# A change to a kernel

A Trainium2 kernel in raw Bass. Each change is traced through the code before it is run; then its result is given, and at the end why.

## The inputs

From the reference program:

~~~python
D_MODEL = 1024
BATCH = 1
SEQ = 256
DEPTH = 1
GRID_W = 64
NA_HEADS = 8
NA_HEAD_DIM = 64
NA_ROWS = 8
NA_COLS = 16
SWA_Q_HEADS = 8
SWA_KV_HEADS = 2
SWA_HEAD_DIM = 64
SWA_WINDOW = 128
SWA_BLOCK = 128
ROPE_THETA = 10000.0
N_EXPERTS = 32
TOP_K = 4
D_FF_EXPERT = 1024
SWIGLU_LIMIT = 7.0
SWIGLU_ALPHA = 1.702
EXPERT_BLOCK = 256
RMS_EPS = 1e-5
NA_WIDTH = NA_HEADS * NA_HEAD_DIM
SWA_Q_WIDTH = SWA_Q_HEADS * SWA_HEAD_DIM
SWA_KV_WIDTH = SWA_KV_HEADS * SWA_HEAD_DIM
IN_SIZES = (NA_WIDTH, NA_WIDTH, NA_WIDTH, SWA_Q_WIDTH, SWA_KV_WIDTH, SWA_KV_WIDTH, D_MODEL, D_MODEL)
D_IN = sum(IN_SIZES)
IN_SPLITS = tuple(int(v) for v in np.cumsum(IN_SIZES)[:-1])
kernel_name = 'hybrid_natten_swa_moe_encoder'
_drawn_inputs = setup_inputs
def setup_inputs(seed: int = 0) -> dict:
    key = jax.random.key(seed)
    ks = jax.random.split(key, 18)
    f32 = jnp.float32
    def nrm(k, shape, scale):
        return jax.random.normal(k, shape, f32) * scale
    return {
        'x': nrm(ks[0], (BATCH, SEQ, D_MODEL), 1.0),
        'norm1_g': 1.0 + nrm(ks[1], (DEPTH, D_MODEL), 0.02),
        'w_in': nrm(ks[2], (DEPTH, D_MODEL, D_IN), D_MODEL ** -0.5),
        'b_in': nrm(ks[3], (DEPTH, D_IN), 0.02),
        'na_rpb': nrm(ks[4], (DEPTH, NA_HEADS, 2 * NA_ROWS - 1, 2 * NA_COLS - 1), 0.5),
        'swa_sinks': nrm(ks[5], (DEPTH, SWA_Q_HEADS), 1.0),
        'w_up_a': nrm(ks[6], (DEPTH, NA_WIDTH, D_MODEL), NA_WIDTH ** -0.5),
        'w_up_b': nrm(ks[7], (DEPTH, SWA_Q_WIDTH, D_MODEL), SWA_Q_WIDTH ** -0.5),
        'w_out': nrm(ks[8], (DEPTH, D_MODEL, D_MODEL), D_MODEL ** -0.5),
        'norm2_g': 1.0 + nrm(ks[9], (DEPTH, D_MODEL), 0.02),
        'w_router': nrm(ks[10], (DEPTH, D_MODEL, N_EXPERTS), D_MODEL ** -0.5),
        'b_router': nrm(ks[11], (DEPTH, N_EXPERTS), 0.01),
        'w1': nrm(ks[12], (DEPTH, N_EXPERTS, D_MODEL, 2 * D_FF_EXPERT), D_MODEL ** -0.5),
        'b1': nrm(ks[13], (DEPTH, N_EXPERTS, 2 * D_FF_EXPERT), 0.02),
        'w2': nrm(ks[14], (DEPTH, N_EXPERTS, D_FF_EXPERT, D_MODEL), D_FF_EXPERT ** -0.5),
        'b2': nrm(ks[15], (DEPTH, N_EXPERTS, D_MODEL), 0.02),
        'final_g': 1.0 + nrm(ks[16], (D_MODEL,), 0.02),
    }
def setup_inputs(seed=0):
    import zlib
    import numpy as np
    out = dict(_drawn_inputs(seed))
    spreads = {}
    factors = {'swa_sinks': 64.0,
     'b1': 14.988,
     'b2': 17.365,
     'final_g': 23.39,
     'norm1_g': 3.84,
     'norm2_g': 4.646,
     'b_router': 5.13}
    for name, (base, spread) in spreads.items():
        noise = np.random.default_rng([zlib.crc32(name.encode()), seed]).standard_normal(out[name].shape)
        drawn = base * np.exp(spread * noise) if base else spread * noise
        out[name] = __import__('jax').numpy.asarray(drawn.astype(out[name].dtype))
    for name, factor in factors.items():
        out[name] = (out[name] * factor).astype(out[name].dtype)
    return out
~~~

## The kernel

This version passes the check below. Parts that the changes do not touch are left out, as marked.

~~~python
from contextlib import ExitStack
import numpy as np
import concourse.bass as bass
from concourse import mybir
F32 = mybir.dt.float32
BF16 = mybir.dt.bfloat16
I32 = mybir.dt.int32
ALU = mybir.AluOpType
ACT = mybir.ActivationFunctionType
AX = mybir.AxisListType
P = 128
D = 1024
T = 256
MT = T // P
KD = D // P
GRID_W, ROWS, NA_ROWS, NA_COLS = 64, 4, 8, 16
HEADS, DH = 8, 64
NA_W = HEADS * DH
KV_HEADS = 2
WINDOW = 128
THETA = 10000.0
E, TOPK, FF = 32, 4, 1024
LIMIT, ALPHA, EPS = 7.0, 1.702, 1e-5
D_IN = 3 * NA_W + NA_W + 2 * KV_HEADS * DH + 2 * D
SCALE = DH ** -0.5
CW = 256
SLOT_F = 2048
SLOTS = 12
N_IN = D_IN // CW
N_UP = 4
# ... lines 31 to 40 stand in the diff
OVER_MAX = T * TOPK // (CAP + 1)
NBC = E + OVER
DR = 6
# ... lines 44 to 47 left out
_W_KEPT = [("ident", P), ("before", P), ("slot", P), ("over", OVER), ("expert", 1), ("groups", PARTS * E), ("fold", E)]
_W_ATTN = [("rot", P), ("dup", 2 * P), ("dup_rot", 2 * P), ("cos", T), ("sin", T), ("na_mask", GRID_W),
           ("swa_mask", MT * T)]
KEPT_W, ATTN_W = (sum(w for _, w in part) for part in (_W_KEPT, _W_ATTN))
CONST = {}
# ... lines 53 to 57 left out
def shape_constants():
    c = np.zeros((P, CONST_W), np.float32)
    half = DH // 2
# ... lines 61 to 79 left out
    first = np.clip(col - NA_COLS // 2, 0, GRID_W - NA_COLS)[:, None]
# ... lines 81 to 93 left out
class Chain:
    def __init__(self, eng, sem):
        self.eng, self.sem, self.base, self.n = eng, sem, 0, 0
    def link(self, ins):
        ins.then_inc(self.sem, 1)
        self.n += 1
        self.eng.wait_ge(self.sem, self.base + self.n)
def build_block(nc, consts, vec_in, xT_in, norm1_g, w_in, b_in, na_rpb, swa_sinks, w_up_a, w_up_b, w_out,
                norm2_g, w_router, b_router, w1, b1, w2, b2, final_g, out):
    with ExitStack() as ctx:
        def sb(name, shape, dt=F32):
# ... lines 105 to 167 stand in the diff
        minus_half = sb("minus_half", [P, MT])
        ssq = sb("ssq", [P, 3, MT])
        msq = sb("msq", [P, 3, MT])
        rstd = sb("rstd", [P, 3, MT])
        mx = sb("mx", [P, 2, 2])
# ... lines 173 to 179 stand in the diff
        neg_top = sb("neg_top", [P, MT])
# ... lines 181 to 194 stand in the diff
        over = sb("over", [E, OVER])
        ctrl = sb("ctrl", [1, OVER + 1], I32)
        b1_pick = sb("b1_pick", [PARTS * E, CAP], BF16)
        bank = ctx.enter_context(nc.psum_tensor("bank", [P, 8, 512], F32))
# ... lines 199 to 202 left out
        first_landed = [sem(f"first_chunk_landed{n}") for n in range(2)]
        xg1_ready, square_done, sq_sum_ready = sem("xg1_ready"), sem("square_done"), sem("sq_sum_ready")
# ... lines 205 to 218 stand in the diff
        ones_set, ssq_act = sem("ones_set"), sem("ssq_act")
        msq_ready, rstd_ready = sem("msq_ready"), sem("rstd_ready")
        proj_read_dve, proj_read_act = sem("proj_read_dve"), sem("proj_read_act")
        masked_bias, rope_done, rope_ready = sem("masked_bias"), sem("rope_done"), sem("rope_ready")
        scores_done, max_ready, exp_ready = sem("scores_done"), sem("max_ready"), sem("exp_ready")
        prob_ready, probT_done, probT_ready = sem("prob_ready"), sem("probT_done"), sem("probT_ready")
        o_done, o_ready, sig_ready = sem("o_done"), sem("o_ready"), sem("sig_ready")
        merged_ready, out_block_done = sem("merged_ready"), sem("out_block_done")
        x2T_ready, x2_sq_ready, x2_sum_ready = sem("x2T_ready"), sem("x2_sq_ready"), sem("x2_sum_ready")
        x2_turned, x2n_ready, wr_ready, x2_ssq_done = sem("x2_turned"), sem("x2n_ready"), sem("wr_ready"), sem("x2_ssq_done")
        logT_done, logT_ready, log_done = sem("logT_done"), sem("logT_ready"), sem("log_done")
# ... lines 230 to 234 left out
        gate_ready, sigm_ready, hid_ready = sem("gate_ready"), sem("sigm_ready"), sem("hid_ready")
        hidT_done, hidT_ready = sem("hidT_done"), sem("hidT_ready")
        scatT_done, scatT_ready, down_ready, scatter_done = sem("scatT_done"), sem("scatT_ready"), sem("down_ready"), sem("scatter_done")
        y_done, out_ready, out_stored = sem("y_done"), sem("out_ready"), sem("out_stored")
        def C(name):
            at = CONST[name]
            if at.start < KEPT_W:
                return cst[:, at]
            return attn_cst[:, at.start - KEPT_W:at.stop - KEPT_W]
        def slot_of(chunk):
# ... lines 245 to 259 stand in the diff
        UNIT_C = [5, 6, 7, 8, 12, 13, 14, 15]
        TURN_C = [6, 7, 8, 9, 13, 14, 15, 16]
# ... lines 262 to 267 left out
        FIRST = [slice(0, 2), slice(2, 4), slice(4, KD)]
        BG, BU, BX, BH = 0, 1, 2, 3
        BY, LOG, LOGN, SSQ, RANK = 4, 1, 2, 0, 0
        def bcast(v, at, n):
# ... lines 272 to 276 left out
        def _(sp):
            for n, ks in enumerate(FIRST):
                cols = slice(ks.start * CW, ks.stop * CW)
                sp.dma_start(xT[:, ks, :], xT_in[:, ks, :]).then_inc(xT_landed[n], 16)
                sp.dma_start(ring[:, 0, cols], w_in[0][:, cols]).then_inc(first_landed[n] if n < 2 else landed[0], 16)
            def chunk_source(n):
                if n < N_IN:
                    return w_in[n]
                n -= N_IN
                if n < N_UP:
# ... lines 287 to 293 stand in the diff
                if n == 2:
                    sp.dma_start(attn_cst, consts[:, KEPT_W:]).then_inc(consts_landed, 16)
                    sp.dma_start(cst[:, P:], consts[:, P:KEPT_W]).then_inc(kept_consts_landed, 16)
                if n == 3:
                    sp.dma_start(tables[:], na_rpb).then_inc(bias_landed, 16)
# ... lines 299 to 334 stand in the diff
            with sp.If(n_over > 0):
# ... lines 336 to 349 stand in the diff
            pool.memset(ones[:], 1.0).then_inc(ones_set, 1)
            pool.memset(minus_half[:], -0.5).then_inc(pool_step, 1)
            pool.wait_ge(pool_step, 1)
            def power(n, tiles, count):
                pool.wait_ge(msq_ready, count)
                pool.tensor_tensor(rstd[:, n, tiles], msq[:, n, tiles], minus_half[:, tiles], ALU.pow).then_inc(rstd_ready, 1)
            power(0, slice(0, MT), 1)
            pool.wait_ge(bias_landed, 16)
            pool.wait_ge(consts_landed, 16)
            for hd in range(HEADS):
                v = na_bias[:, hd, :].rearrange("p (a c) -> p a c", c=GRID_W)
                mask = C("na_mask").rearrange("p (o c) -> p o c", o=1).to_broadcast([P, DR, GRID_W])
                pool.tensor_tensor(v, v, mask, ALU.add).then_inc(masked_bias, 1)
            pool.wait_ge(kept_consts_landed, 16)
            pool.tensor_copy(before_16[:], C("before")).then_inc(consts_16, 1)
# ... lines 365 to 369 left out
        def _(pe):
            def project_first():
# ... lines 372 to 380 left out
                last.then_inc(chunk_used, 1)
# ... lines 382 to 387 left out
            def spread_scale():
# ... lines 389 to 391 left out
                last.then_inc(scale_done, 1)
            def project(c):
# ... lines 394 to 399 left out
                pe.wait_ge(landed[slot_of(c)], landings(c))
# ... lines 401 to 422 left out
                last.then_inc(chunk_used, 1)
            def scores(u):
# ... lines 425 to 437 left out
                last.then_inc(scores_done, 1)
# ... lines 439 to 452 left out
            def attend(u):
# ... lines 454 to 457 left out
                if u:
                    pe.wait_ge(o_ready, u)
# ... lines 460 to 464 left out
                last.then_inc(o_done, 1)
            def rotate():
                pe.wait_ge(consts_landed, 16)
                pe.wait_ge(proj_read_dve, GATE_C)
                pe.wait_ge(o_ready, 4)
# ... lines 470 to 490 left out
            for n in range(N_UP):
                c, branch = N_IN + n, n % 2
                if n == 0:
                    pe.wait_ge(o_ready, 4)
                    pe.wait_ge(max_ready, UNITS)
                if n == 1:
                    pe.wait_ge(o_ready, UNITS)
                    pe.wait_ge(proj_read_act, N_IN - 2 - GATE_C)
                if n == 2:
                    pe.wait_ge(proj_read_act, N_IN - GATE_C)
                w = ring[:, slot_of(c), :].rearrange("p (k n) -> p k n", n=512)
                pe.wait_ge(landed[slot_of(c)], landings(c))
# ... lines 503 to 506 left out
                last.then_inc(chunk_used, 1)
            def out_block(b, ks):
                c = N_IN + N_UP + b // 2
                w = ring[:, slot_of(c), :].rearrange("p (k n) -> p k n", n=CW)
                if ks[0] == 0:
                    pe.wait_ge(landed[slot_of(c)], landings(c))
# ... lines 513 to 519 left out
                if ks[-1] == KD - 1:
                    last.then_inc(chunk_used if b % 2 else out_block_done, 1)
            def turn_x2(b):
# ... lines 523 to 526 left out
                if b % 4 == 3:
                    last.then_inc(x2_turned, 1)
            def router_product(half):
                pe.wait_ge(wr_ready, 1)
                pe.wait_ge(x2T_ready, 4 * half + 4)
# ... lines 532 to 536 left out
            first, second = list(range(0, 4)), list(range(4, KD))
# ... lines 538 to 547 left out
            def square_product(b):
# ... lines 549 to 552 left out
                if b == KD - 1:
                    last.then_inc(x2_ssq_done, 1)
# ... lines 555 to 559 left out
            pe.wait_ge(kept_consts_landed, 16)
# ... lines 561 to 564 left out
            last.then_inc(log_done, 1)
# ... lines 566 to 576 left out
            last.then_inc(count_done, 1)
            def gather():
# ... lines 579 to 585 stand in the diff
                    last = pe.transpose(quarter(dst)[:, j, :], src(j), C("ident"))
                last.then_inc(done, 1)
            turn_gathered = lambda: turn(BX, lambda j: xg[:, j * P:(j + 1) * P], 4, xgT_done)
            def add_b2():
                pe.wait_ge(b2_landed, 4 * 16)
                for m in range(MT):
                    for a in range(2):
                        rows = slice(E * (2 * m + a), E * (2 * m + a + 1))
                        pe.matmul(bank[:, BY + 2 * m + a, :], shareT[rows, m * P:(m + 1) * P],
                                  b2_sb[rows, a * 512:(a + 1) * 512], start=False, stop=False, skip_group_check=True)
# ... lines 596 to 617 left out
            def scatter(closes=False):
                for m in range(MT):
                    for a in range(2):
                        rows = slice(CAP * a, CAP * (a + 1))
                        last = pe.matmul(bank[:, BY + 2 * m + a, :], scatT[rows, m * P:(m + 1) * P], down_s[rows, :],
# ... lines 623 to 627 left out
            parts = [(BG, 0), (BG, 1), (BU, 0), (BU, 1)]
            LIST_K = [2, 4, 6]
            TURN_F = 4
            def add_b1(b):
                pe.wait_ge(b1_pick_ready, b + 1)
                pe.wait_ge(scatT_ready, b + 1)
# ... lines 634 to 658 stand in the diff
                pe.wait_ge(pick_ready, b + 2)
                gather()
                pe.wait_ge(hid_ready, b + 1)
                turn(BH, lambda j: hid[:, j * P:(j + 1) * P], 4, hidT_done)
                pe.wait_ge(pick_g_ready, b + 1)
                turn(BU, lambda m: pick_g[:, m, :], MT, scatT_done)
                pe.wait_ge(hidT_ready, b + 1)
# ... lines 666 to 674 stand in the diff
                        turn_gathered()
# ... lines 676 to 682 stand in the diff
            pe.sem_inc(scatT_done, 1)
# ... lines 684 to 687 left out
            pe.wait_ge(b1_split, 1)
# ... lines 689 to 704 stand in the diff
            pe.wait_ge(scatT_ready, n_over + (E + 1))
            scatter(closes=True)
        @block.vector
        def _(dve):
            ch = Chain(dve, dve_step)
            def norm1():
                dve.wait_ge(vec_landed, 16)
                for n, ks in enumerate(FIRST):
                    dve.wait_ge(xT_landed[n], 16)
                    for k in range(ks.start, ks.stop):
                        g1 = vec[:, D_IN // P + k:D_IN // P + k + 1]
                        dve.tensor_scalar(xg1[:, k, :], xT[:, k, :], g1, None, ALU.mult).then_inc(xg1_ready, 1)
                dve.wait_ge(square_done, 3)
                dve.tensor_reduce(sq_sum, square[:].rearrange("p k t -> p t k"), AX.X, ALU.add).then_inc(sq_sum_ready, 1)
                dve.wait_ge(ssq_done, 1)
                dve.tensor_scalar(msq[:, 0, :], bank[:, BQ, 0:MT], 1.0 / D, EPS, ALU.mult, ALU.add).then_inc(msq_ready, 1)
# ... lines 721 to 725 left out
                dve.wait_ge(scale_done, 1)
                dve.wait_ge(xg1_ready, KD)
                ch.link(dve.tensor_copy(kraw[:], half_(BR)[:, 0, :]))
                scale = kraw[:].rearrange("p (o t) -> p o t", o=1).to_broadcast([P, 2, T])
                for k in range(0, KD, 2):
                    dve.tensor_tensor(hT[:, k:k + 2, :], xg1[:, k:k + 2, :], scale, ALU.mult).then_inc(hT_scaled, 2)
            norm1()
            def read_projection(c):
                dve.wait_ge(chunk_used, c + 1)
# ... lines 735 to 756 left out
            def rotary():
                two = lambda n: C(n).rearrange("p (o t) -> p o t", o=1).to_broadcast([P, 2, T])
                dve.wait_ge(rope_done, 1)
                for b in range(2):
                    q = qbT[:, 2 * b:2 * b + 2, :]
                    dve.tensor_tensor(rtmp[:], half_(BT + b), two("sin"), ALU.mult)
                    ch.link(dve.tensor_tensor(q, q, two("cos"), ALU.mult))
                    ch.link(dve.tensor_tensor(q, q, rtmp[:], ALU.add))
                dve.tensor_tensor(rtmp[:], half_(BO), two("cos"), ALU.mult)
                ch.link(dve.tensor_tensor(rtmp2[:], half_(BK), two("sin"), ALU.mult))
                dve.tensor_tensor(kbT, rtmp[:], rtmp2[:], ALU.add).then_inc(rope_ready, 1)
            def softmax_front(u):
# ... lines 769 to 774 stand in the diff
                if u < 4:
                    if u == 0:
                        dve.wait_ge(masked_bias, HEADS)
                    for qt in range(MT):
                        bias = na_bias[:, 2 * pair:2 * pair + 2, (2 - 2 * qt) * GRID_W:(2 - 2 * qt + ROWS) * GRID_W]
                        last = dve.tensor_tensor(s[:, :, qt, :], bank[:, BS:BS + 2, qt * T:(qt + 1) * T], bias, ALU.add)
                else:
                    mask = C("swa_mask").rearrange("p (o t) -> p o t", o=1).to_broadcast([P, 2, MT * T])
                    last = dve.tensor_tensor(s[:].rearrange("p i m t -> p i (m t)"), bank[:, BS:BS + 2, :], mask, ALU.add)
                ch.link(last)
                ch.link(dve.tensor_reduce(mx[:], s[:], AX.X, ALU.max))
# ... lines 786 to 789 left out
                dve.tensor_scalar(neg_mx[:], mx[:], -1.0, None, ALU.mult).then_inc(max_ready, 1)
            def softmax_back(u):
# ... lines 792 to 795 left out
                ch.link(dve.reciprocal(den[:], den[:]))
                for i in range(2):
                    inv = den[:, i, :].rearrange("p (m o) -> p m o", o=1).to_broadcast([P, MT, T])
                    last = dve.tensor_tensor(s[:, i, :, :], s[:, i, :, :], inv, ALU.mult)
                last.then_inc(prob_ready, 1)
            def read_output(u):
                dve.wait_ge(o_done, u + 1)
                dve.tensor_copy(oT[:, u, :], bank[:, BO, 0:T]).then_inc(o_ready, 1)
            for c in range(N_IN):
                turned, scored = unit_at(TURN_C, c), unit_at(UNIT_C, c)
                if c == 5:
# ... lines 807 to 812 stand in the diff
                    softmax_front(scored)
                if scored is not None:
                    softmax_back(scored)
# ... lines 816 to 829 stand in the diff
            dve.wait_ge(sig_ready, 1)
            dve.wait_ge(proj_read_act, N_IN - GATE_C)
            for hf in range(2):
                ga, gb = gates[:, 4 * hf:4 * hf + 4, :], gates[:, KD + 4 * hf:KD + 4 * hf + 4, :]
                lifted = lambda b: bank[:, b:b + 2, :].rearrange("p b (a t) -> p (b a) t", t=T)
                dve.wait_ge(chunk_used, N_IN + 2 * hf + 1)
                dve.tensor_tensor(ga, ga, lifted(UPB[2 * hf]), ALU.mult)
                dve.wait_ge(chunk_used, N_IN + 2 * hf + 2)
                ch.link(dve.tensor_tensor(gb, gb, lifted(UPB[2 * hf + 1]), ALU.mult))
                dve.tensor_tensor(ga, ga, gb, ALU.add).then_inc(merged_ready, 1)
# ... lines 840 to 842 left out
            for b in range(KD):
                if b % 2:
                    dve.wait_ge(chunk_used, N_IN + N_UP + b // 2 + 1)
                else:
                    dve.wait_ge(out_block_done, b // 2 + 1)
                dve.tensor_tensor(xT[:, b, :], xT[:, b, :], half_(OUTB[b % 3])[:, 0, :], ALU.add).then_inc(x2T_ready, 1)
# ... lines 849 to 853 left out
            dve.tensor_copy(logT[:], bank[:, LOG, 0:T]).then_inc(logT_ready, 1)
            dve.wait_ge(x2_ssq_done, 1)
            dve.tensor_scalar(msq[:, 1, :], bank[:, SSQ, 0:MT], 1.0 / D, EPS, ALU.mult, ALU.add).then_inc(msq_ready, 1)
            dve.wait_ge(rstd_ready, 2)
            dve.wait_ge(log_done, 1)
            for m in range(MT):
                last = dve.scalar_tensor_tensor(out=logit[:, m, :], in0=bank[:, LOGN, m * E:(m + 1) * E],
                                                scalar=rstd[:, 1, m:m + 1], in1=br_b[:], op0=ALU.mult, op1=ALU.add)
            ch.link(last)
            for m in range(MT):
                last = dve.max(top8[:, m, :], logit[:, m, :])
            ch.link(last)
            dve.tensor_scalar(neg_top[:], top8[:, :, 0], -1.0, None, ALU.mult).then_inc(top_ready, 1)
            fourth = top8[:, :, TOPK - 1:TOPK].to_broadcast([P, MT, E])
            dve.tensor_tensor(equal[:], logit[:], fourth, ALU.is_equal)
            ch.link(dve.tensor_tensor(above[:], logit[:], fourth, ALU.is_gt))
            ch.link(dve.tensor_reduce(n_gt[:], above[:], AX.X, ALU.add))
            for m in range(MT):
# ... lines 872 to 878 stand in the diff
            ch.link(dve.tensor_scalar(place[:, :, 0:E], chosen[:], 1.0, FAR, ALU.subtract, ALU.mult))
            dve.wait_ge(rank_done, 1)
            rank = bank[:, RANK, 0:MT * E].rearrange("p (m e) -> p m e", m=MT)
            dve.tensor_tensor(place[:, :, 0:E], rank, place[:, :, 0:E], ALU.add).then_inc(place_ready, 1)
            dve.wait_ge(place_ready, 1)
            dve.wait_ge(kept_consts_landed, 16)
            def make_pick(col):
                for m in range(MT):
                    last = dve.tensor_scalar(pick[:, m, :], C("slot")[:, 0:CAP], place[:, m, col], rstd[:, 1, m:m + 1],
                                             ALU.is_equal, ALU.mult)
                last.then_inc(pick_ready, 1)
            def make_b1_pick(col):
                dve.tensor_copy(b1_pick[:], is_exp[:, col].to_broadcast([PARTS * E, CAP])).then_inc(b1_pick_ready, 1)
# ... lines 892 to 897 left out
            def scale_gathered(b):
                dve.wait_ge(xgT_done, b + 1)
                g2 = vec[:, D_IN // P + KD:D_IN // P + 2 * KD].rearrange("p (a j) -> p j a", a=2)
                for a in range(2):
                    cols = lambda v: v.rearrange("p (j a s) -> p j a s", j=4, a=2)[:, :, a, :]
# ... lines 903 to 914 left out
            def count_blocks():
# ... lines 916 to 921 left out
                dve.tensor_tensor(extra[:, 0:1], extra[:, 1:2], extra[:, 3:4], ALU.add).then_inc(extra_ready, 1)
            def list_blocks():
# ... lines 924 to 930 left out
                dve.tensor_tensor(sel_off[:], from_j[:], over[:], ALU.mult).then_inc(tr_ready, 1)
                dve.wait_ge(tr_done, 1)
                dve.tensor_copy(shareT, bank[:, BH, 0:T])
                dve.tensor_copy(placeT, bank[0:E, BH, T:2 * T]).then_inc(tr_ready, 1)
# ... lines 935 to 945 left out
            def expert_block(b, first=False):
                one, nxt = bass.ds(b, 1), bass.ds(b + 1, 1)
                dve.wait_ge(scatT_done, b + 1)
                for m in range(MT):
                    last = dve.tensor_scalar(pick_g[:, m, :], C("slot"), place[:, m, one], share[:, m, one],
                                             ALU.is_equal, ALU.mult)
                last.then_inc(pick_g_ready, 1)
                dve.wait_ge(xg_done, b + 1)
                make_pick(nxt)
                if first:
                    list_blocks()
                    chain[0] = ch.n
# ... lines 958 to 968 stand in the diff
                scale_gathered(b + 1)
                dve.wait_ge(chunk_used, b * BLK + PRE + BLK)
                dve.wait_ge(scatter_done, b + 1)
                dve.tensor_copy(down_s, bank[:, BH, :]).then_inc(down_ready, 1)
                assert ch.n == STEPS
            expert_block(0, first=True)
            with dve.Fori(1, E) as b:
                expert_block(b)
            n_over = dve.value_load(ctrl[0:1, OVER:OVER + 1], min_val=0, max_val=OVER_MAX)
            with dve.If(n_over > 0):
                with dve.Fori(0, OVER_MAX) as j:
                    with dve.If(j < n_over):
                        expert_block(j + E)
# ... lines 982 to 984 left out
            for m in range(MT):
                dve.wait_ge(ssq_act, 1 + m)
                dve.tensor_scalar(msq[:, 2, m:m + 1], ssq[:, 2, m:m + 1], 1.0 / D, EPS,
                                  ALU.mult, ALU.add).then_inc(msq_ready, 1)
# ... lines 989 to 995 stand in the diff
            act.dma_start(vec[:], vec_in).then_inc(vec_landed, 16)
# ... lines 997 to 999 left out
            act.dma_start(sink_b[:], bcast(swa_sinks, 0, HEADS)).then_inc(attn_small_landed, 16)
            for n, ks in enumerate(FIRST):
                act.wait_ge(xT_landed[n], 16)
                act.activation(square[:, ks, :], xT[:, ks, :], ACT.Square).then_inc(square_done, 1)
# ... lines 1004 to 1014 left out
            def read_probs(u):
                act.wait_ge(probT_done, u + 1)
                if u:
                    act.wait_ge(o_done, u)
                act.activation(probT[:].rearrange("p i k t -> p (i k t)"),
                               bank[:, BT:BT + 2, :].rearrange("p b n -> p (b n)"), ACT.Identity).then_inc(probT_ready, 1)
            def read_gates(c):
                act.wait_ge(chunk_used, c + 1)
# ... lines 1023 to 1027 left out
            for c in range(N_IN + 1):
                turned, scored = unit_at(TURN_C, c), unit_at(UNIT_C, c)
                if turned is not None:
# ... lines 1031 to 1033 left out
                if scored is not None:
                    exponentials(scored)
                if c == LAST_PLAIN:
                    act.wait_ge(proj_read_act, c - GATE_C)
                    n = 2 * (c - GATE_C)
                    act.activation(gates[:, 0:n, :], gates[:, 0:n, :], ACT.Sigmoid).then_inc(sig_ready, 1)
# ... lines 1040 to 1046 stand in the diff
                act.activation(x2_sq[:, b, :], xT[:, b, :], ACT.Square).then_inc(x2_sq_ready, 1)
                if b == 5:
                    copy_x2(0)
            copy_x2(1)
            act.wait_ge(top_ready, 1)
# ... lines 1052 to 1066 stand in the diff
                copy_gathered(b + 1)
                act.wait_ge(scatT_done, b + 2)
# ... lines 1069 to 1080 stand in the diff
                with act.Fori(0, OVER_MAX) as j:
                    with act.If(j < n_over):
                        expert_block(j + E)
                    act.nop()
# ... lines 1085 to 1091 stand in the diff
def tiles_of(inputs):
    def rows_and_columns(w, n, width):
        return w.reshape(-1, P, n, width).transpose(2, 1, 0, 3).reshape(n, P, SLOT_F)
    def row_groups(w, n):
        return w.reshape(E, n, -1, P, w.shape[-1]).transpose(0, 1, 3, 2, 4).reshape(E, n, P, PAIR_F)
    def bias_rows(rpb):
        r, q, a, k = np.ogrid[0:2, 0:GRID_W, 0:DR, 0:GRID_W]
        off = NA_COLS - 1 + k - q
        row = np.broadcast_to(NA_ROWS - 1 - 2 - r + a, (2, GRID_W, DR, GRID_W))
# ... lines 1101 to 1112 left out
            "w1": row_groups(w["w1"], W1_CH), "w2": row_groups(w["w2"], W2_CH)}
# ... lines 1114 to 1127 left out
~~~

## The check

Each version is built for the chip and then run in the instruction-level simulator with its race detector on. The run must end, and the outputs must be finite and agree with the reference within bounds. A version can fail by a data race, a semaphore race, a deadlock, NaN or inf, wrong values, a read of memory that it has not written, or a refusal by the build. The simulator fills memory that was never written with NaN and refuses most reads of bytes that still belong to an earlier tile.

## Change 1, to the kernel above

~~~diff
--- before.py
+++ after.py
@@ -31,10 +31,9 @@
 N_OUT = D // CW
 PRE = N_IN + N_UP + N_OUT
 PAIR_F = 2 * SLOT_F
-PAIRS = SLOTS // 2
+PAIRS = 12
 W1_CH, W2_CH = D // (2 * P), FF // (4 * P)
-HELD = 10
-HELD_EARLY = 6
+EARLY_AT = 7
 CAP = 64
 PARTS = 3
 OVER = 16
@@ -105,63 +104,59 @@
             return ctx.enter_context(nc.sbuf_tensor(name, shape, dt))
         def sem(name):
             return ctx.enter_context(nc.semaphore(name))
-        ring = sb("ring", [P, SLOTS, SLOT_F])
+        ring = sb("ring", [P, 2 * PAIRS, SLOT_F])
         cst = sb("cst", [P, KEPT_W])
-        hT = sb("hT", [P, KD, T])
-        h2 = hT[:].rearrange("p k t -> p (k t)").rearrange("p (m d) -> p m d", m=MT)
-        held = sb("held", [P, HELD, SLOT_F])
+        x2n = sb("x2n", [P, MT, D])
+        work = sb("work", [P, 3200])
         pairs = ring[:].rearrange("p (s two) n -> p s (two n)", two=2)
-        arena = held[:].rearrange("p s n -> p (s n)")
-        left, right = [0], [HELD * SLOT_F]
+        arena = ring[:, 2 * EARLY_AT:2 * (PAIRS - 1), :].rearrange("p s n -> p (s n)")
+        left = [0]
         def attn_buf(n):
             left[0] += n
             return arena[:, left[0] - n:left[0]]
-        def late_buf(n):
-            right[0] -= n
-            return arena[:, right[0]:right[0] + n]
-        xT = late_buf(KD * T).rearrange("p (k t) -> p k t", t=T)
-        wr = late_buf(KD * E).rearrange("p (k e) -> p k e", e=E)
-        gates = late_buf(2 * KD * T).rearrange("p (k t) -> p k t", t=T)
+        cut = lambda a, n: work[:, a:a + n]
+        hT = attn_buf(KD * T).rearrange("p (k t) -> p k t", t=T)
+        gates = pairs[:, PAIRS - 1, :].rearrange("p (k t) -> p k t", t=T)
+        xT = cut(0, KD * T).rearrange("p (k t) -> p k t", t=T)
+        rtmp = cut(2048, 2 * T).rearrange("p (g t) -> p g t", t=T)
+        kraw = cut(2560, T)
+        wr = cut(2816, KD * E).rearrange("p (k e) -> p k e", e=E)
+        b2_sb = cut(2048, D)
+        oT = x2n[:].rearrange("p m d -> p (m d)").rearrange("p (b t) -> p b t", t=T)
         xg1 = gates[:, 0:KD, :]
         square = hT
         merged = gates[:, 0:KD, :]
         x2_sq = gates[:, KD:2 * KD, :]
-        work = sb("work", [P, 4224])
-        cut = lambda a, n: work[:, a:a + n]
-        qaT = cut(0, 1024).rearrange("p (b t) -> p b t", t=T)
-        kaT = cut(1024, 1024).rearrange("p (b t) -> p b t", t=T)
-        oT = cut(2048, 2048).rearrange("p (b t) -> p b t", t=T)
-        xg = cut(0, 512)
-        xgT = cut(512, 512)
-        gate_s, up_s, sig_s = (cut(1024 + 512 * n, 512) for n in range(3))
-        hid = up_s
-        hidT = cut(2560, 512)
-        down_s = cut(3072, 512)
-        scatT = cut(3584, 256)
-        pick = cut(3840, 128).rearrange("p (m s) -> p m s", m=MT)
-        pick_g = cut(3968, 256).rearrange("p (m s) -> p m s", m=MT)
+        gate_s, sig_s, xgT = (cut(512 * n, 512) for n in range(3))
+        hid = gate_s
+        xg = sig_s
+        pick_g = cut(1536, 256).rearrange("p (m s) -> p m s", m=MT)
+        scatT = cut(1792, 256)
+        hidT = cut(2048, 512)
+        down_s = cut(2560, 512)
+        pick = cut(3072, 128).rearrange("p (m s) -> p m s", m=MT)
+        qaT = attn_buf(4 * T).rearrange("p (b t) -> p b t", t=T)
+        kaT = attn_buf(4 * T).rearrange("p (b t) -> p b t", t=T)
         qbT = attn_buf(4 * T).rearrange("p (b t) -> p b t", t=T)
         kbT = attn_buf(2 * T).rearrange("p (g t) -> p g t", t=T)
         attn_cst = attn_buf(ATTN_W)
-        kraw = sb("kraw", [P, T])
-        rtmp = sb("rtmp", [P, 2, T])
         rtmp2 = attn_buf(2 * T).rearrange("p (g t) -> p g t", t=T)
         v_sb = attn_buf(MT * (NA_W + P)).rearrange("p (m n) -> p m n", m=MT)
         v_bias = attn_buf(NA_W + P)
-        tables = sb("tables", [P, HEADS * DR * GRID_W])
-        na_bias = tables[:].rearrange("p (h w) -> p h w", h=HEADS)
-        b1_raw = tables[0:PARTS * E, 0:2 * FF]
-        b1_parts = tables[0:PARTS * E, 2 * FF:3 * FF].bitcast(BF16)
-        b2_sb = tables[:, 0:D]
+        tables = attn_buf(HEADS * DR * GRID_W)
+        na_bias = tables.rearrange("p (h w) -> p h w", h=HEADS)
+        b1_parts = sb("b1_parts", [PARTS * E, FF])[:].bitcast(BF16)
         share_rep = scatT.rearrange("p (m r e) -> p m r e", m=MT, e=E)
+        prob_at = left[0]
         prob = [attn_buf(2 * MT * T).rearrange("p (i m t) -> p i m t", m=MT, t=T) for n in range(2)]
         probT = attn_buf(4 * T).rearrange("p (i k t) -> p i k t", k=2, t=T)
-        sq_sum = attn_buf(T)
-        diag = attn_buf(T).rearrange("p (m t) -> p m t", m=MT)
-        assert left[0] <= right[0] and HELD_EARLY * SLOT_F <= right[0]
+        sq_sum = arena[:, prob_at:prob_at + T]
+        diag = arena[:, prob_at + T:prob_at + 2 * T].rearrange("p (m t) -> p m t", m=MT)
+        b1_raw = arena[0:PARTS * E, prob_at:prob_at + 2 * FF]
+        assert left[0] <= 2 * (PAIRS - 1 - EARLY_AT) * SLOT_F
         n_vec = D_IN // P + 2 * KD
         vec = sb("vec", [P, n_vec])
-        gf_b = held[:, 0, 0:D]
+        gf_b = pairs[:, 1, 0:D]
         sink_b = sb("sink_b", [P, HEADS])
         br_b = sb("br_b", [P, E])
         ones = sb("ones", [P, P])
@@ -173,7 +168,7 @@
         neg_mx = sb("neg_mx", [P, 2, 2])
         den = sb("den", [P, 2, 2])
         e_sink = sb("e_sink", [P, 2, 2])
-        logT = kraw
+        logT = x2_sq[:, 1, :]
         logit = sb("logit", [P, MT, E])
         top8 = sb("top8", [P, MT, 8])
         n_gt = sb("n_gt", [P, MT])
@@ -181,14 +176,14 @@
         g_sum = sb("g_sum", [P, MT])
         above = sb("above", [P, MT, E])
         equal = sb("equal", [P, MT, E])
-        nth = sb("nth", [P, MT, E])
         chosen = sb("chosen", [P, MT, E], BF16)
         before_16 = sb("before_16", [P, P], BF16)
         ones_16 = sb("ones_16", [P, P], BF16)
         place = sb("place", [P, MT, NBC])
+        nth = place[:, :, 0:E]
         share = sb("share", [P, MT, NBC])
         is_exp = sb("is_exp", [PARTS * E, NBC])
-        shareT, placeT = rtmp[:, 0, :], rtmp[0:E, 1, :]
+        shareT, placeT = sig_s[:, 0:T], sig_s[0:E, T:2 * T]
         extra = sb("extra", [E, 4])
         from_j = sb("from_j", [E, OVER])
         sel_off = sb("sel_off", [E, OVER])
@@ -205,14 +200,13 @@
         ssq_done, diag_ready, scale_done = sem("ssq_done"), sem("diag_ready"), sem("scale_done")
         hT_scaled = sem("hT_scaled")
         ident_landed, consts_landed, vec_landed = sem("ident_landed"), sem("consts_landed"), sem("vec_landed")
-        kept_consts_landed, held_landed = sem("kept_consts_landed"), sem("held_landed")
-        half_placed = sem("half_placed")
+        kept_consts_landed = sem("kept_consts_landed")
         attn_small_landed, bias_landed = sem("attn_small_landed"), sem("bias_landed")
         final_g_landed = sem("final_g_landed")
         route_landed, b1_landed, b2_landed = sem("route_landed"), sem("b1_landed"), sem("b2_landed")
         b1_split = sem("b1_split")
         landed = [sem(f"chunk_landed{n}") for n in range(SLOTS)]
-        pair_landed = [sem(f"pair_landed{n}") for n in range(PAIRS)]
+        pair_landed = [[sem(f"pair_landed{par}_{c}") for c in range(W1_CH + W2_CH)] for par in range(2)]
         chunk_used = sem("chunk_used")
         dve_step = sem("dve_step")
         pool_step = sem("pool_step")
@@ -245,15 +239,11 @@
             return chunk % SLOTS
         def landings(chunk):
             return 16 * (chunk // SLOTS + 1)
-        def pair_of(c):
-            return (c + 1) % PAIRS
-        def used_before(blk, c):
-            if isinstance(blk, int) and blk == 0:
-                return PRE - SLOTS + 1 + 2 * pair_of(c) + 1 if c < PAIRS - 1 else PRE
-            return (blk - 1) * BLK + PRE + c + 1
+        def pair_of(par, c):
+            return (c + 1) % BLK if par else BLK + c
         BLK = W1_CH + W2_CH
         assert PRE == 2 * SLOTS + 1
-        assert BLK == PAIRS and N_IN * CW == D_IN
+        assert 2 * BLK == PAIRS and N_IN * CW == D_IN
         UNITS = HEADS
         GATE_C = 9
         ROPE_C = GATE_C + 1
@@ -287,7 +277,15 @@
                     return (w_up_a, w_up_b)[n % 2][n // 2]
                 n -= N_UP
                 return w_out[n]
+            def load_chunk(blk, c, par, used):
+                sp.wait_ge(chunk_used, used)
+                sp.dma_start(pairs[:, pair_of(par, c), :], pair_source(blk, c)).then_inc(pair_landed[par][c], 16)
+            def pair_source(e, c):
+                w, at = (w1, c) if c < W1_CH else (w2, c - W1_CH)
+                return w[bass.ds(e, 1), at].rearrange("e p n -> p (e n)")
             for n in range(1, PRE):
+                if n == SLOTS:
+                    sp.dma_start(pairs[:, pair_of(0, 0), :], pair_source(0, 0)).then_inc(pair_landed[0][0], 16)
                 if n >= SLOTS:
                     sp.wait_ge(chunk_used, n - SLOTS + 1)
                 sp.dma_start(ring[:, slot_of(n), :], chunk_source(n)).then_inc(landed[slot_of(n)], 16)
@@ -299,36 +297,29 @@
                 if n == 8:
                     sp.dma_start(wr[:], w_router[0].rearrange("(k p) e -> p k e", p=P)).then_inc(route_landed, 16)
                     sp.dma_start(br_b[:], bcast(b_router, 0, E)).then_inc(route_landed, 16)
-                if n == PRE - 2:
-                    sp.wait_ge(scores_done, UNITS)
+                if n == 5:
+                    sp.wait_ge(scale_done, 1)
                     for part in range(PARTS):
                         sp.dma_start(b1_raw[part * E:(part + 1) * E, :], b1[0]).then_inc(b1_landed, 16)
-            def pair_source(e, c, cols=slice(0, PAIR_F)):
-                w, at = (w1, c) if c < W1_CH else (w2, c - W1_CH)
-                return w[bass.ds(e, 1), at, :, cols].rearrange("e p n -> p (e n)")
-            def load_held(first, last):
-                for n in range(first, last):
-                    sp.dma_start(held[:, n, :], pair_source(E - HELD + n, BLK - 1, slice(SLOT_F, PAIR_F))).then_inc(held_landed, 16)
-            def load_expert(e, blk, has_held=False):
-                for c in range(BLK):
-                    cols = slice(0, SLOT_F if has_held and c == BLK - 1 else PAIR_F)
-                    sp.wait_ge(chunk_used, used_before(blk, c))
-                    sp.dma_start(pairs[:, pair_of(c), cols], pair_source(e, c, cols)).then_inc(pair_landed[c], 16)
-            sp.wait_ge(o_ready, UNITS)
-            load_held(0, HELD_EARLY)
-            load_expert(0, 0)
-            sp.wait_ge(b1_split, 1)
+            up, outp = N_IN, N_IN + N_UP
+            load_chunk(1, 0, 1, up - 1)
+            sp.wait_ge(o_done, UNITS)
+            for c in range(1, 5):
+                load_chunk(0, c, 0, up)
+            load_chunk(1, 1, 1, up + 1)
+            load_chunk(1, 2, 1, up + 3)
+            load_chunk(1, 3, 1, outp + 1)
+            load_chunk(1, 4, 1, outp + 3)
+            load_chunk(1, 5, 1, outp + 4)
+            sp.wait_ge(log_done, 1)
             for r in range(4):
                 sp.dma_start(b2_sb[E * r:E * (r + 1), :], b2[0]).then_inc(b2_landed, 16)
-            sp.wait_ge(x2_ssq_done, 1)
-            load_held(HELD_EARLY, HELD - 1)
-            sp.wait_ge(x2_turned, 2)
-            load_held(HELD - 1, HELD)
-            with sp.Fori(1, E - HELD) as blk:
-                load_expert(blk, blk)
-            with sp.Fori(E - HELD, E) as blk:
-                load_expert(blk, blk, has_held=True)
-            sp.wait_ge(chunk_used, PRE + (E - HELD + 1) * BLK)
+            load_chunk(0, 5, 0, PRE)
+            with sp.Fori(1, E // 2) as j:
+                for par in range(2):
+                    for c in range(BLK):
+                        load_chunk(2 * j + par, c, par, (2 * j + par - 2) * BLK + (PRE + c + 1))
+            sp.wait_ge(chunk_used, PRE + (E - 1) * BLK + 1)
             sp.dma_start(gf_b, bcast(final_g, 0, D)).then_inc(final_g_landed, 16)
             sp.wait_ge(ctrl_ready, 1)
             n_over = sp.value_load(ctrl[0:1, OVER:OVER + 1], min_val=0, max_val=OVER_MAX)
@@ -336,14 +327,15 @@
                 with sp.Fori(0, OVER_MAX) as j:
                     with sp.If(j < n_over):
                         e = sp.value_load(ctrl[0:1, bass.ds(j, 1)], min_val=0, max_val=E - 1)
-                        load_expert(e, j + E)
+                        for c in range(BLK):
+                            load_chunk(e, c, 0, j * BLK + (PRE + (E - 1) * BLK + c + 1))
                     sp.nop()
                 sp.nop()
             for m in range(MT):
                 for a in range(2):
                     sp.wait_ge(out_ready, 2 * m + a + 1)
                     sp.dma_start(out[0, m * P:(m + 1) * P, a * 512:(a + 1) * 512],
-                                 h2[:, m, a * 512:(a + 1) * 512]).then_inc(out_stored, 16)
+                                 x2n[:, m, a * 512:(a + 1) * 512]).then_inc(out_stored, 16)
             sp.wait_ge(out_stored, 2 * 16 * MT)
         @block.gpsimd
         def _(pool):
@@ -579,7 +571,7 @@
                 for m in range(MT):
                     for a in range(2):
                         last = pe.matmul(bank[CAP * a:CAP * (a + 1), BX, :], pick[:, m, :],
-                                         h2[:, m, a * 512:(a + 1) * 512], start=m == 0, stop=m == 1)
+                                         x2n[:, m, a * 512:(a + 1) * 512], start=m == 0, stop=m == 1)
                 last.then_inc(xg_done, 1)
             def turn(dst, src, n, done):
                 for j in range(n):
@@ -634,25 +626,25 @@
                 for q, (bk, a) in enumerate(parts):
                     pe.matmul(bank[CAP * a:CAP * (a + 1), bk, :], b1_pick[:], b1_parts[:, q * 512:(q + 1) * 512],
                               start=True, stop=False)
-            def expert_block(b, first=False, half=None):
+            def expert_block(b, par, landings, first=False):
                 if not first:
                     add_b1(b)
                 pe.wait_ge(xgT_ready, b + 1)
                 for k in range(D // P):
                     if k % 2 == 0:
-                        pe.wait_ge(pair_landed[k // 2], b * 16 + 16)
+                        pe.wait_ge(pair_landed[par][k // 2], landings)
+                    if first and k == D // P - 1:
+                        add_b2()
                     at = k % 2 * SLOT_F
                     kT = xgT[:, (k % 4) * P + k // 4 * CAP:(k % 4) * P + (k // 4 + 1) * CAP]
                     for q, (bk, a) in enumerate(parts):
                         last = pe.matmul(bank[CAP * a:CAP * (a + 1), bk, :], kT,
-                                         pairs[:, pair_of(k // 2), at + q * 512:at + (q + 1) * 512],
+                                         pairs[:, pair_of(par, k // 2), at + q * 512:at + (q + 1) * 512],
                                          start=False, stop=k == D // P - 1)
                     if k % 2:
                         last.then_inc(chunk_used, 1)
                     if first and k in LIST_K:
                         list_blocks(LIST_K.index(k))
-                if first:
-                    add_b2()
                 if not first:
                     pe.wait_ge(down_ready, b)
                     scatter()
@@ -666,9 +658,7 @@
                 for f in range(FF // P):
                     c = W1_CH + f // 4
                     if f % 4 == 0:
-                        pe.wait_ge(pair_landed[c], b * 16 + 16)
-                    if half is not None and f == FF // P - 2:
-                        pe.wait_ge(half_placed, half + 1)
+                        pe.wait_ge(pair_landed[par][c], landings)
                     at = f % 4 * D
                     if f == TURN_F:
                         pe.wait_ge(xg_ready, b + 2)
@@ -676,7 +666,7 @@
                     fT = hidT[:, (f % 4) * P + f // 4 * CAP:(f % 4) * P + (f // 4 + 1) * CAP]
                     for a in range(2):
                         last = pe.matmul(bank[CAP * a:CAP * (a + 1), BH, :], fT,
-                                         pairs[:, pair_of(c), at + a * 512:at + (a + 1) * 512],
+                                         pairs[:, pair_of(par, c), at + a * 512:at + (a + 1) * 512],
                                          start=f == 0, stop=f == FF // P - 1)
                     if f % 4 == 3:
                         last.then_inc(chunk_used, 1)
@@ -689,16 +679,16 @@
             add_b1(0)
             pe.wait_ge(xg_ready, 1)
             turn_gathered()
-            expert_block(0, first=True)
-            with pe.Fori(1, E - HELD) as b:
-                expert_block(b)
-            with pe.Fori(0, HELD) as i:
-                expert_block(i + (E - HELD), half=i)
+            expert_block(0, 0, 16, first=True)
+            expert_block(1, 1, 16)
+            with pe.Fori(1, E // 2) as j:
+                for par in range(2):
+                    expert_block(2 * j + par, par, j * 16 + 16)
             n_over = pe.value_load(ctrl[0:1, OVER:OVER + 1], min_val=0, max_val=OVER_MAX)
             with pe.If(n_over > 0):
                 with pe.Fori(0, OVER_MAX) as j:
                     with pe.If(j < n_over):
-                        expert_block(j + E)
+                        expert_block(j + E, 0, j * 16 + 16 * (E // 2 + 1))
                     pe.nop()
                 pe.nop()
             pe.wait_ge(down_ready, n_over + E)
@@ -769,6 +759,7 @@
                 pair, s = u % 4, prob[u % 2]
                 if u == 0:
                     dve.wait_ge(consts_landed, 16)
+                    dve.wait_ge(b1_split, 1)
                 dve.wait_ge(scores_done, u + 1)
                 if u >= 2:
                     dve.wait_ge(probT_done, u - 1)
@@ -807,6 +798,15 @@
                     dve.wait_ge(attn_small_landed, 48)
                 if 1 <= c <= GATE_C:
                     read_projection(c - 1)
+                if c == 4:
+                    dve.wait_ge(b1_landed, 16 * PARTS)
+                    mid, low = slice(E, 2 * E), slice(2 * E, 3 * E)
+                    ch.link(dve.tensor_copy(b1_parts, b1_raw))
+                    ch.link(dve.tensor_tensor(b1_raw, b1_raw, b1_parts, ALU.subtract))
+                    dve.tensor_copy(b1_parts[mid, :], b1_raw[mid, :])
+                    ch.link(dve.tensor_copy(b1_parts[low, :], b1_raw[low, :]))
+                    ch.link(dve.tensor_tensor(b1_raw[low, :], b1_raw[low, :], b1_parts[low, :], ALU.subtract))
+                    dve.tensor_copy(b1_parts[low, :], b1_raw[low, :]).then_inc(b1_split, 1)
                 if unit_at(TURN_C, c - 1) is not None:
                     read_output(unit_at(TURN_C, c - 1))
                 if scored is not None:
@@ -816,14 +816,6 @@
                 if c == ROPE_C:
                     rotary()
             read_output(UNITS - 1)
-            dve.wait_ge(b1_landed, 16 * PARTS)
-            mid, low = slice(E, 2 * E), slice(2 * E, 3 * E)
-            ch.link(dve.tensor_copy(b1_parts, b1_raw))
-            ch.link(dve.tensor_tensor(b1_raw, b1_raw, b1_parts, ALU.subtract))
-            dve.tensor_copy(b1_parts[mid, :], b1_raw[mid, :])
-            ch.link(dve.tensor_copy(b1_parts[low, :], b1_raw[low, :]))
-            ch.link(dve.tensor_tensor(b1_raw[low, :], b1_raw[low, :], b1_parts[low, :], ALU.subtract))
-            dve.tensor_copy(b1_parts[low, :], b1_raw[low, :]).then_inc(b1_split, 1)
             dve.wait_ge(route_landed, 32)
             g2 = vec[:, D_IN // P + KD:D_IN // P + 2 * KD].rearrange("p (k o) -> p k o", o=1)
             dve.tensor_tensor(wr, wr, g2.to_broadcast([P, KD, E]), ALU.mult).then_inc(wr_ready, 1)
@@ -872,7 +864,7 @@
                 last = dve.tensor_tensor_scan(nth[:, m, :], ones[:, 0:E], equal[:, m, :], n_gt[:, m:m + 1],
                                               ALU.mult, ALU.add)
             ch.link(last)
-            ch.link(dve.scalar_tensor_tensor(out=equal[:], in0=nth[:], scalar=float(TOPK), in1=equal[:],
+            ch.link(dve.scalar_tensor_tensor(out=equal[:], in0=nth, scalar=float(TOPK), in1=equal[:],
                                              op0=ALU.is_le, op1=ALU.mult))
             dve.tensor_tensor(chosen[:], above[:], equal[:], ALU.add).then_inc(chosen_ready, 1)
             dve.wait_ge(chosen_ready, 1)
@@ -958,11 +950,12 @@
                 ch.base, ch.n = b * STEPS + chain[0], 0
                 dve.wait_ge(chunk_used, b * BLK + PRE + W1_CH)
                 dve.tensor_scalar(gate_s, bank[:, BG, :], LIMIT, None, ALU.min).then_inc(gate_ready, 1)
-                ch.link(dve.tensor_scalar(up_s, bank[:, BU, :], LIMIT, -LIMIT, ALU.min, ALU.max))
+                ch.link(dve.tensor_scalar(bank[:, BU, :], bank[:, BU, :], LIMIT, -LIMIT, ALU.min, ALU.max))
                 dve.wait_ge(gate_ready, b + 1)
-                ch.link(dve.scalar_tensor_tensor(out=up_s, in0=up_s, scalar=1.0, in1=gate_s, op0=ALU.add, op1=ALU.mult))
+                ch.link(dve.scalar_tensor_tensor(out=bank[:, BU, :], in0=bank[:, BU, :], scalar=1.0, in1=gate_s,
+                                                 op0=ALU.add, op1=ALU.mult))
                 dve.wait_ge(sigm_ready, b + 1)
-                dve.tensor_tensor(hid, up_s, sig_s, ALU.mult).then_inc(hid_ready, 1)
+                dve.tensor_tensor(hid, bank[:, BU, :], sig_s, ALU.mult).then_inc(hid_ready, 1)
                 make_b1_pick(nxt)
                 dve.wait_ge(hidT_done, b + 1)
                 dve.tensor_copy(hidT, bank[:, BH, :]).then_inc(hidT_ready, 1)
@@ -989,7 +982,7 @@
                 dve.wait_ge(rstd_ready, 3 + m)
                 for a in range(2):
                     cols = slice(a * 512, (a + 1) * 512)
-                    dve.scalar_tensor_tensor(out=h2[:, m, cols], in0=bank[:, BY + 2 * m + a, :], scalar=rstd[:, 2, m:m + 1],
+                    dve.scalar_tensor_tensor(out=x2n[:, m, cols], in0=bank[:, BY + 2 * m + a, :], scalar=rstd[:, 2, m:m + 1],
                                              in1=gf_b[:, cols], op0=ALU.mult, op1=ALU.mult).then_inc(out_ready, 1)
         @block.scalar
         def _(act):
@@ -1040,7 +1033,7 @@
             def copy_x2(a):
                 act.wait_ge(x2_turned, a + 1)
                 for m in range(MT):
-                    last = act.activation(h2[:, m, a * 512:(a + 1) * 512], bank[:, BY + 2 * m + a, :], ACT.Identity)
+                    last = act.activation(x2n[:, m, a * 512:(a + 1) * 512], bank[:, BY + 2 * m + a, :], ACT.Identity)
                 last.then_inc(x2n_ready, 1)
             for b in range(KD):
                 act.wait_ge(x2T_ready, b + 1)
@@ -1052,15 +1045,13 @@
             for m in range(MT):
                 last = act.activation(share[:, m, 0:E], logit[:, m, :], ACT.Exp, bias=neg_top[:, m:m + 1])
             last.then_inc(top_exp, 1)
-            def copy_gathered(b):
+            def copy_gathered(b, first=False):
                 act.wait_ge(xg_done, b + 1)
+                if not first:
+                    act.wait_ge(hid_ready, b)
                 act.activation(xg, bank[:, BX, :], ACT.Identity).then_inc(xg_ready, 1)
             act.sem_inc(scatT_ready, 1)
-            copy_gathered(0)
-            def place_held(i):
-                act.wait_ge(chunk_used, (i + (E - HELD)) * BLK + PRE)
-                act.activation(pairs[:, pair_of(BLK - 1), SLOT_F:], held[:, bass.ds(i, 1), :].rearrange("p s n -> p (s n)"),
-                               ACT.Identity).then_inc(half_placed, 1)
+            copy_gathered(0, first=True)
             def expert_block(b):
                 act.wait_ge(gate_ready, b + 1)
                 act.activation(sig_s, gate_s, ACT.Sigmoid, scale=ALPHA).then_inc(sigm_ready, 1)
@@ -1069,12 +1060,8 @@
                 act.wait_ge(scatter_done, b + 1)
                 act.activation(scatT, bank[:, BU, 0:T], ACT.Identity).then_inc(scatT_ready, 1)
             expert_block(0)
-            with act.Fori(1, E - HELD) as b:
+            with act.Fori(1, E) as b:
                 expert_block(b)
-            act.wait_ge(held_landed, 16 * HELD)
-            with act.Fori(0, HELD) as i:
-                place_held(i)
-                expert_block(i + (E - HELD))
             act.wait_ge(ctrl_ready, 1)
             n_over = act.value_load(ctrl[0:1, OVER:OVER + 1], min_val=0, max_val=OVER_MAX)
             with act.If(n_over > 0):
@@ -1085,7 +1072,7 @@
                 act.nop()
             for m in range(MT):
                 act.wait_ge(y_done, m + 1)
-                act.activation(h2[:, m, :], bank[:, BY + 2 * m:BY + 2 * m + 2, :].rearrange("p b n -> p (b n)"), ACT.Square,
+                act.activation(x2n[:, m, :], bank[:, BY + 2 * m:BY + 2 * m + 2, :].rearrange("p b n -> p (b n)"), ACT.Square,
                                accum_out=ssq[:, 2, m:m + 1]).then_inc(ssq_act, 1)
 _INS = ["x", "norm1_g", "w_in", "b_in", "na_rpb", "swa_sinks", "w_up_a", "w_up_b", "w_out", "norm2_g",
         "w_router", "b_router", "w1", "b1", "w2", "b2", "final_g"]
~~~

### Trace

1. Hunks in order.
- Constants: `PAIRS = 12`, `EARLY_AT = 7`; `HELD` and `HELD_EARLY` go.
- Buffers: `ring` grows to 24 slots; `held`, separate `hT`, `kraw`, `rtmp` and `tables` go; `x2n` and `b1_parts` are new; `work` is 3200 with new cuts; attention buffers move into ring slots 14 to 21, gates into slots 22 and 23.
- `logT` becomes `x2_sq[:, 1, :]`; `nth` becomes `place[:, :, 0:E]`; `shareT`/`placeT` lie in `sig_s`.
- Semaphores: `held_landed` and `half_placed` go; `pair_landed` is 2 x 6.
- SP: new `load_chunk` schedule, b1 at n == 5, b2 after `log_done`, `gf_b` in pair 1.
- PE: `par` and `landings`, `add_b2` before k == 7.
- DVE: b1 split moves to c == 4; up values stay in bank BU.
- ACT: `copy_gathered` waits `hid_ready`; `place_held` is removed.

2. Does SBUF hold it? Bytes per partition, changed tensors only. Before: ring 98304, held 81920, hT 8192, work 16896, kraw 1024, rtmp 2048, tables 12288, nth 256, sum 220928. After: ring 196608, x2n 8192, work 12800, b1_parts 4096, sum 221696, so +768. The unchanged tensors: cst 2116, vec 200, ones 512, place and share 768, logit/above/equal 768, the bf16 tiles 768, and the rest near 860, about 5992. Total about 227688 against 229376 active in a partition. Against the active size some 1.6 KiB remains, about 1.4 KiB after 32-byte rounding, before any DMA scratch. The old total, about 226920, already exceeds the Trainium skill's roughly 208 KiB usable after DMA scratch, so that scratch is evidently not charged in full here. It fits, with a small residual doubt.

3. Arena: 8 x 2048 = 16384 floats. hT 2048, qaT 3072, kaT 4096, qbT 5120, kbT 5632, attn_cst (1728) 7360, rtmp2 7872, v_sb 9152, v_bias 9792, tables 12864 = `prob_at`, prob 14912, probT 15936. The assert holds. `b1_raw` is 12864 to 14912, exactly the two prob buffers.

4. Does b1 collide with sq_sum/diag or with prob? SP at n == 5 does `sp.wait_ge(scale_done, 1)`; PE raises that after reading diag, and matmuls complete in order, so the earlier sq_sum product is finished too. Chunks 1 to 5 are already issued, so this wait starves nothing the norm needs. On DVE the split at c == 4 waits `b1_landed` 48; `softmax_front(0)`, at c == 5, waits `b1_split` before prob is written. `b1_parts` has its own tensor and `add_b1(0)` still follows `pe.wait_ge(b1_split, 1)`. The number of chain links is unchanged. Nothing is left open here.

5. First loads. `pair_of(0, c)` = 6 + c; `pair_of(1, c)` = 1, 2, 3, 4, 5, 0. Pair 6 (slots 12, 13) has no other user, so the unguarded load at n == 12 is free. Pair 1 holds chunks 14 and 15: needs 16, waits up - 1 = 16. Pair 2, chunks 16 and 17: needs 18, waits 18. Pair 3, 18 and 19: 20, waits 20. Pair 4, 20 and 21: 22, waits outp + 1 = 22. Pair 5, 22 and 23: 24, waits 24. Pair 0, chunk 24: 25, waits 25. All agree.

6. Do pairs 7 to 10 overwrite live attention data? SP waits `o_done` 8 and `chunk_used` 17. PE has then finished every projection (hT), score (qaT, kaT, qbT, kbT) and the last attend (v_sb, probT). DVE's last mask and bias reads precede prob, which precedes the last attend. Pool's mask adds precede `masked_bias`. Closed by `sp.wait_ge(o_done, UNITS)`.

7. Pair 11 holds gates, merged, x2_sq and logT. Its load follows `sp.wait_ge(log_done, 1)` and chunk_used 25. log_done comes from PE transposing logT; the printed `square_product` stands ahead of it, and merged was read by the out blocks. Safe as far as printed.

8. Is the logT alias safe? DVE writes `logT[:]`, now x2_sq block 1, and only afterwards does `dve.wait_ge(x2_ssq_done, 1)`. The write therefore needs block 1's square already consumed when the copy starts. The calls of `square_product` and `router_product` (lines 538 to 547, 555 to 559) and the DVE lines 849 to 853 are left out. `x2_sum_ready` suggests that squares are combined there. No printed line shows the race and none rules it out; this remains the main doubt.

9. Steady loads. Block 2 (j=1, par 0), c=0 waits 0 x 6 + 26, which is block 0's first use. Block 17 (j=8, par 1), c=3 waits 15 x 6 + 29 = 119: block 15's chunk 3. Block 31, c=5 waits 29 x 6 + 31 = 205: block 29's chunk 5. PE waits j*16 + 16 on a semaphore raised once per j plus once before: matches. Overflow j=0 is the 17th par 0 landing: 16 x 17 = 272, equal to 16*(E//2 + 1). Its SP wait, PRE + 31 x 6 + c + 1, is after block 30 and, for j >= 1, exactly the previous overflow block. Each semaphore has one DMA in flight, which the Trainium skill's DMA page asks for. `gf_b` in pair 1 waits for block 31's chunk 0, its last reader.

10. Work cuts. xT is 0 to 2048, under gate_s, sig_s/xg, xgT, pick_g and scatT. The first new writes follow routing or `xg_done`, so PE's turns and router products and ACT's squares (consumed by x2_ssq_done) are past. b2_sb, 2048 to 3072, covers rtmp, kraw and wr; `log_done` is after all three. hidT and down_s overwrite it only after `hidT_done`, later on PE than `add_b2`.

11. sig_s has three tenants. Block 0: ACT writes xg, PE turns it, DVE waits `tr_done` (PE at k == 4) and writes shareT and placeT. `list_blocks` at 6 and `add_b2` before the k == 7 matmuls read them; ACT's sigmoid comes after `chunk_used` and `gate_ready`. That explains the moved `add_b2`. Next, xg for b+1 must await hid's read of sig_s: `act.wait_ge(hid_ready, b)` with argument b+1 gives that. Could it deadlock? PE gathers (xg_done b+2) before waiting hid_ready, and waits xg_ready only at f == 4; no cycle.

12. hid = gate_s: DVE writes it after `sigm_ready` and a linked read. Bank BU in place: fp32 writes, one PSUM input per instruction, legal by the Trainium skill's PSUM page. Does PE touch BU meanwhile? It runs scatter (banks 4 to 7) and gather (bank 2); `turn(BU, ...)` comes after `hid_ready`. No collision. add_b1's next start comes after scatT_ready.

13. nth in place: scan, linked read, then the linked rewrite of place; same engine with waits. oT in x2n: the up products precede `x2_turned`, then ACT writes. The final Square and the DVE output use x2n after `y_done` and `ssq_act`.

14. Weighing: no printed fault. The riskiest new access is logT on x2_sq block 1, whose ordering lies in unseen lines; were it wrong, a data race would come first. Next is the narrow SBUF margin. The riskiest visible one, xg in sig_s, is closed by `act.wait_ge(hid_ready, b)`. The forecast is a pass.

Verdict before the run: it passes the check (chance of passing: 75 in 100).

### Result

The version passed the check. It also gave the right result on a Trainium2 chip.

## Why change 1 passed

A near version failed with a data race:

~~~text
RaceCondition: Single-core race (core 0)
WRITE(work) without proper synchronization with prior op READ(work) which is PE instruction #644, but this WRITE is only synchronized with PE instructions through #643.
Prior Instruction I-1182 :  PE Matmult wait:S[b2_landed]>=64 out=[dt.float32@bank_set+2048:[[4096, 128], [1, 512]]] in=[dt.float32@work_set+2048:[[3200, 32], [1, 512]], dt.float32@work_set+512:[[3200, 32], [1, 128]]] start_tensor_calc=False stop_tensor_calc=False tile_size=(32, 128) tile_position=(0, 0) 
[cut]
~~~

From that version to this one:

~~~diff
--- before.py
+++ after.py
@@ -634,4 +634,6 @@
                     if k % 2 == 0:
                         pe.wait_ge(pair_landed[par][k // 2], landings)
+                    if first and k == D // P - 1:
+                        add_b2()
                     at = k % 2 * SLOT_F
                     kT = xgT[:, (k % 4) * P + k // 4 * CAP:(k % 4) * P + (k // 4 + 1) * CAP]
@@ -644,6 +646,4 @@
                     if first and k in LIST_K:
                         list_blocks(LIST_K.index(k))
-                if first:
-                    add_b2()
                 if not first:
                     pe.wait_ge(down_ready, b)
~~~

The easiest break is `sig_s`, columns 512 to 1023 of `work`. It now holds xg, then `shareT` and `placeT`, then ACT's sigmoid. In block 0, `add_b2` reads `shareT`, and `act.activation(sig_s, gate_s, ACT.Sigmoid, scale=ALPHA)` overwrites it. ACT waits only on `gate_ready`, which DVE raises after `dve.wait_ge(chunk_used, b * BLK + PRE + W1_CH)`, the increment on the last k == 7 matmul.

In the near version `add_b2` stood after that matmul. The message fits: matmul #644 reads `work_set+2048` (`b2_sb`) and `work_set+512` (`shareT`) and writes `bank_set+2048` (bank 4, `BY`), while the write to `work` is ordered only through #643. That is the matmul that increments `chunk_used`, because #644 is the first matmul of `add_b2`, which directly followed it. The message does not name the writer, but the printed lines leave only the sigmoid: xg of the next block waits for `xg_done`, and hidT and down_s overwrite `b2_sb` only after `hidT_done`, both raised later on PE than `add_b2`.

Here `if first and k == D // P - 1:` puts `add_b2()` before the k == 7 matmuls. The rule is the TensorE page's: matmuls start and complete in program order, so the later increment covers `add_b2`. In the kernel before this change `shareT` lay in the separate `rtmp`, which the sigmoid did not touch. xg of the next block is kept off `sig_s` by `act.wait_ge(hid_ready, b)`.

The trace in hindsight. Step 11 decided it: it put ACT's sigmoid after `chunk_used` and `gate_ready`, and gave that as the reason for the moved `add_b2`. The recounts agree: 221696 bytes for the changed tensors and about 227688 in all, arena end 15936, waits 16 to 25, 119, 205 and 272. Step 8 (logT on x2_sq block 1) rested on left-out lines, as did step 7's order of the squares before `log_done`, step 10's order after routing and step 11's `tr_done` at k == 4. The pass reports no race there, and the build settles step 2's space doubt. The final weighing ranked logT above `sig_s`, though the near run broke at `sig_s`.

To carry over. When a buffer is re-cut so that an operand of one matmul shares bytes with a later engine's output, check that this matmul is issued no later than the one whose increment releases that writer.
